# A change to a kernel

A Trainium2 kernel in Tile. Each change is traced through the code before it is run; then its result is given, and at the end why.

## The inputs

From the reference program:

~~~python
D_MODEL = 1024
BATCH = 1
SEQ = 512
DEPTH = 1
GRID_W = 64
N_MEM = 256
HEAD_DIM = 64
NA_HEADS = 6
NA_WIDTH = NA_HEADS * HEAD_DIM
NA_WIN_ROWS = 8
NA_WIN_COLS = 16
RW_HEADS = 6
RW_WIDTH = RW_HEADS * HEAD_DIM
DECAY_LORA = 64
AAA_LORA = 64
GATE_LORA = 128
MEM_HEADS = 4
MEM_WIDTH = MEM_HEADS * HEAD_DIM
N_BRANCH = 3
N_EXPERTS = 16
EC_CAPACITY = 2
EXPERT_FF = 2 * D_MODEL
RMS_EPS = 1e-6
GN_EPS = 64e-5
IN_WIDTHS = (NA_WIDTH, NA_WIDTH, NA_WIDTH, RW_WIDTH, RW_WIDTH, RW_WIDTH, DECAY_LORA, AAA_LORA, GATE_LORA, MEM_WIDTH, D_MODEL, D_MODEL, D_MODEL)
D_IN = sum(IN_WIDTHS)
CHUNK = 64
MIX_A_WIDTH = D_MODEL // 2
MIX_B_WIDTH = D_MODEL - MIX_A_WIDTH
A_GROUPS = 8
A_GROUP_DIM = MIX_A_WIDTH // A_GROUPS
A_BLOCK = 128
B_HEADS = 8
B_HEAD_DIM = MIX_B_WIDTH // B_HEADS
B_LEFT_CHUNKS = 8
B_BAND = (B_LEFT_CHUNKS + 1) * CHUNK
REL_CLIP = 128
PEER_HEADS = 8
PEER_NKEYS = 128
PEER_EXPERTS = PEER_NKEYS * PEER_NKEYS
PEER_QDIM = 256
PEER_HALF = PEER_QDIM // 2
EPS = 1e-6
def setup_inputs(seed=0):
    out = dict(first_inputs(seed))
    for name, value in second_inputs(seed + 1).items():
        if name != "x":
            out[name + "_2"] = value
    return out
def setup_inputs(seed=0):
    import zlib
    import numpy as np
    out = dict(_drawn_inputs(seed))
    spreads = {}
    factors = {'norm_mix_g': 3.11,
     'norm_mem_g': 8.0,
     'na_rpb': 5.493,
     'rw_mu_w': 7.635,
     'rw_w2': 2.843,
     'rw_a0': 3.193,
     'rw_k_k': 27.675,
     'rw_k_a': 4.714,
     'rw_ln_g': 23.326,
     'rw_ln_b': 18.137,
     'norm_ffn_g': 3.375,
     'ln_mix_g_2': 3.97,
     'gmlp_norm_g_2': 20.282,
     'q_norm_g_2': 8.0,
     'k_norm_g_2': 8.0,
     'rel_bias_2': 24.149,
     'ln_ffn_g_2': 64.0,
     'gmlp_b_s_2': 3.545}
    for name, (base, spread) in spreads.items():
        noise = np.random.default_rng([zlib.crc32(name.encode()), seed]).standard_normal(out[name].shape)
        drawn = base * np.exp(spread * noise) if base else spread * noise
        out[name] = jnp.asarray(drawn.astype(out[name].dtype))
    for name, factor in factors.items():
        out[name] = (out[name] * factor).astype(out[name].dtype)
    return out
~~~

## The kernel

This version passes the check below. Parts that the changes do not touch are left out, as marked.

~~~python
import numpy as np
import concourse.bass as bass
import concourse.tile as tile
from concourse import mybir
F32 = mybir.dt.float32
I32 = mybir.dt.int32
U32 = mybir.dt.uint32
F32R = mybir.dt.float32r
AF = mybir.ActivationFunctionType
OP = mybir.AluOpType
AX = mybir.AxisListType
PSUM = bass.MemoryType.PSUM
DRAM = bass.MemoryType.DRAM
NEG = -1e30
# ... lines 15 to 21 left out
def consts():
# ... lines 23 to 35 left out
    for d in range(2):
        for l in (4, 5):
# ... lines 38 to 40 left out
            lm.append(lo if d == 0 else up)
# ... lines 42 to 59 left out
    for name, keys in (("con", glob), ("conc", mixc), ("cona", [k for k in parts if k not in glob + mixc])):
        cols, n = [], 0
        for k in keys:
            v = np.asarray(parts[k], np.float32)
            CON[k] = (name, n, n + v.shape[1])
            n += v.shape[1]
# ... lines 66 to 71 stand in the diff
    L = lambda n: f[n][0]
    d["x"] = f["x"][0]
    d["xp"] = np.ascontiguousarray(f["x"][0].reshape(8, 64, 1024).transpose(1, 0, 2).reshape(512, 1024))
    d["mem"] = f["mem"][0]
    cols, n = [], 0
    def vec(name, v):
# ... lines 78 to 80 left out
        cols.append(v)
    fm = lambda v: v.reshape(-1, 128).T
    vec("g_mem", fm(L("norm_mem_g")))
    vec("mu", np.concatenate([fm(L("rw_mu_rkv")[e, j]) for e in range(2) for j in range(3)], 1))
    vec("mu_wa", np.stack([np.concatenate([L("rw_mu_w")[e], L("rw_mu_a")[e]]) for e in range(2)], 1))
    vec("a0", np.concatenate([fm(L("rw_a0")[e]) for e in range(2)], 1))
    vec("k_k", fm(L("rw_k_k")))
    vec("k_a", fm(L("rw_k_a")))
    vec("r_k", fm(L("rw_r_k").reshape(-1)))
    vec("ln_g", fm(L("rw_ln_g")))
    vec("ln_b", fm(L("rw_ln_b")))
    vec("qn", np.concatenate([L("q_norm_g_2")] * 2)[:, None])
    vec("kn", np.concatenate([L("k_norm_g_2")] * 2)[:, None])
# ... lines 94 to 100 stand in the diff
    c = np.arange(64)
    st = np.clip(c - 8, 0, 48)
    rpb = L("na_rpb")
    blocks = []
    for qt, (k0, k1) in enumerate(NAW):
# ... lines 106 to 112 left out
        blocks.append(np.where(ok[None], rpb[:, ro, co], np.float32(NEG)))
    d["nab"] = np.ascontiguousarray(np.concatenate(blocks, 2).astype(np.float32))
    d["w_mem_kv"] = L("w_mem_kv")
    for b in ("na", "rw", "mem"):
        d["w_b_" + b] = L("w_branch_" + b)
    d["w_out"] = L("w_out")
# ... lines 119 to 128 stand in the diff
    i, j = np.arange(128)[:, None], np.arange(128)[None, :]
    b0 = np.where((j // 64 > i // 64)[None], np.float32(NEG), rb[:, np.clip(i - j, -128, 128) + 128])
# ... lines 131 to 156 stand in the diff
                tc.tile_pool(name="dram", bufs=1, space=DRAM) as dr:
            self.cp, self.dr = cp, dr
            self.cons = {"con": cp.tile([128, I["con"].shape[1]], F32, name="con")}
            nc.sync.dma_start(self.cons["con"], I["con"])
            self.vecs = cp.tile([128, I["vecs"].shape[1]], F32, name="vecs")
            nc.sync.dma_start(self.vecs, I["vecs"])
            self.C = lambda n: self.cons[CON[n][0]][:, CON[n][1]:CON[n][2]]
            self.V = lambda n, i=0, w=1: self.vecs[:, VEC[n][0] + i:VEC[n][0] + i + w]
# ... lines 165 to 198 stand in the diff
        nc.vector.tensor_scalar(r, r, EPS, None, op0=OP.add)
        self.rsq(r)
    def split_T(self, xn, t, hh, hl):
# ... lines 202 to 209 left out
    def rsq(self, t):
        h = self.C("mhalf")
# ... lines 212 to 214 left out
    def to_T(self, psum, ptag, src, n, dst, g=None):
        nc = self.nc
        for k in range(8):
            ps = psum.tile([128, 512], F32, name="tp", tag=ptag)
            for t in range(n):
                nc.tensor.transpose(ps[:, t * 128:(t + 1) * 128], src[:, t, k * 128:(k + 1) * 128], self.ident)
            if g is None:
                nc.scalar.copy(dst[:, k, :], ps[:, :n * 128])
            elif k % 2:
                nc.scalar.activation(dst[:, k, :], ps[:, :n * 128], AF.Copy, scale=self.V(g, k))
            else:
                nc.vector.tensor_scalar(dst[:, k, :], ps[:, :n * 128], self.V(g, k), None, op0=OP.mult)
    def softmax(self, pool, s, w, tag, wt=None):
        nc = self.nc
        nm = pool.tile([128, 1], F32, name="nm", bufs=4)
        nc.vector.tensor_reduce(nm, s, axis=AX.X, op=OP.max, negate=True)
        p = pool.tile([128, wt or w], F32, name="p_" + tag, bufs=3)[:, :w]
# ... lines 232 to 237 left out
    def phase_a(self):
        tc, nc, I, V, C = self.tc, self.nc, self.I, self.V, self.C
        X = self.X
        Xf = X.rearrange("p a b -> p (a b)")
        self.Y = Xf[:, 0:1536].rearrange("p (h t) -> p h t", h=3)
        self.B = Xf[:, 1536:3072].rearrange("p (h t) -> p h t", h=3)
        self.ym = Xf[:, 3072:4096].rearrange("p (h t) -> p h t", h=2)
        self.th_d = self.dr.tile([35, 128, 512], F32, name="th_d")
        with tc.tile_pool(name="a1", bufs=1) as a1:
            self.a1 = a1
            self.aps = tc.alloc_tile_pool(name="awp", bufs=2, space=PSUM)
            a2 = tc.alloc_tile_pool(name="a2", bufs=1)
            self.a2p = a2
            with tc.tile_pool(name="ar", bufs=1, side="right") as ar, \
                    tc.tile_pool(name="arp", bufs=2, space=PSUM, side="right") as arp:
                self.ar, self.arp = ar, arp
                for t in range(4):
                    nc.sync.dma_start(X[:, t, :], I["xp"][t * 128:t * 128 + 128])
                self.load_cona(a1)
                self.hh = ar.tile([128, 8, 512], F32R, name="hh")
                self.hl = ar.tile([128, 8, 512], F32R, name="hl")
                with tc.tile_pool(name="a0", bufs=1) as a0:
                    gA = self.brow(a0, 4, "gA", nc.scalar)
                    rs = a0.tile([128, 4], F32, name="rs")
                    for t in range(4):
                        xn = a0.tile([128, 1024], F32, name="xn", bufs=2)
                        self.rms(X[:, t, :], rs[:, t:t + 1], xn)
                        nc.vector.scalar_tensor_tensor(xn, X[:, t, :], rs[:, t:t + 1], gA, op0=OP.mult, op1=OP.mult)
                        self.split_T(xn, t, self.hh, self.hl)
                    self.a_rw_proj(a0)
                with tc.tile_pool(name="aw", bufs=1) as self.aw:
# ... lines 269 to 271 left out
            with tc.tile_pool(name="mg", bufs=1, reuse_waits="tile") as mgp, \
                    tc.tile_pool(name="amj", bufs=2, space=PSUM, side="right") as self.arp:
                self.mg = mgp.tile([128, 8, 512], F32, name="mg")
                with tc.tile_pool(name="as", bufs=1, side="right", reuse_waits="tile") as self.a_s:
                    with tc.tile_pool(name="an", bufs=1, side="right", reuse_waits="tile") as self.aw:
                        self.a_na_load()
                        self.a_na()
                    with tc.tile_pool(name="am", bufs=1, reuse_waits="tile") as self.aw:
                        self.a_rwout()
                        self.a_mem()
                    with tc.tile_pool(name="ag", bufs=1, reuse_waits="tile") as self.aw:
                        self.a_merge("rw", 8, 3, self.zrw, True)
                        self.a_merge("na", 0, 3, self.yna, False)
                        self.a_merge("mem", 16, 2, self.ym, False)
                with tc.tile_pool(name="ao", bufs=1, side="right", reuse_waits="tile") as self.aw:
                    self.a_out()
            self.aps.release()
    def pj(self, name="pj"):
        return self.arp.tile([128, 512], F32, name=name, tag="pj")
    def proj_blocks(self, b0, evacs, eng=None, src=None):
# ... lines 292 to 302 stand in the diff
                for l, r in ((wh, self.hh), (wh, self.hl), (wl, self.hh)):
                    nc.tensor.matmul(p, l[:, k, :], r[:, k, :], start=(i == 0), stop=(i == 23))
                    i += 1
            ev(p)
    def a_side_proj(self):
        nc, ar = self.nc, self.ar
        def ev(p, f):
            th = ar.tile([128, 512], F32, name="th", bufs=2)
# ... lines 311 to 317 left out
        self.proj_blocks(0, [lambda p, f=f: ev(p, f) for f in range(9)])
        self.proj_blocks(20, [lambda p, f=f: ev(p, f) for f in range(20, 46)])
    def a_na_load(self):
        nc, I, a = self.nc, self.I, self.a_s
        self.yna = a.tile([128, 3, 512], F32, name="yna")
# ... lines 323 to 333 left out
    def a_rw_proj(self, a0):
        nc, I, V, C, a1, a2 = self.nc, self.I, self.V, self.C, self.a1, self.a2p
# ... lines 336 to 346 left out
        def ev(p):
            nc.scalar.activation(nat(self.sg), per(p), AF.Tanh, scale=0.5)
            nc.vector.tensor_scalar(self.sg, self.sg, 0.5, 0.5, op0=OP.mult, op1=OP.add)
        self.proj_blocks(9, [lambda p, i=i: nc.scalar.copy(nat(P[:, i, 1:513]), per(p)) for i in range(9)] +
                         [lambda p: nc.scalar.copy(nat(lat[:, 1:513]), per(p)), ev], eng=nc.vector)
# ... lines 352 to 358 left out
        for d in range(2):
# ... lines 360 to 366 left out
            self.tw.append(tw)
            self.dl.append(dl)
# ... lines 369 to 371 left out
        for hp in range(3):
            nc.vector.tensor_scalar(self.br[:, hp, :], C("bo"), V("r_k", hp), None, op0=OP.mult)
    def a_na(self):
        nc, I, a, ps = self.nc, self.I, self.aw, self.aps
        for hp in range(3):
            nb = [a.tile([128, 1280], F32, name="nab", bufs=2) for _ in range(2)]
            for r in range(2):
                nc.sync.dma_start(nb[r], I["nab"][2 * hp + r])
            off = 0
            for qt, (k0, k1) in enumerate(NAW):
                n = k1 - k0
                po = ps.tile([128, 128], F32, name="po", tag="rc")
                for r in range(2):
# ... lines 385 to 389 left out
                    nc.vector.scalar_tensor_tensor(s[:, :n * 128], p[:, :n * 128], 0.125, nb[r][:, off:off + n * 128],
# ... lines 391 to 397 left out
                    for j in range(n):
                        h = 2 * hp + r
                        nc.tensor.matmul(po[rows, :], self.nv[:, k0 + j, h * 64:h * 64 + 64],
# ... lines 401 to 407 stand in the diff
        nc.sync.dma_start(mm, I["mem"].rearrange("(t p) d -> p t d", p=128))
        rs = a.tile([128, 2], F32, name="rs_m")
# ... lines 410 to 428 left out
        for hp in range(2):
            po = self.pj("pom")
            for r in range(2):
# ... lines 432 to 442 left out
                    nc.scalar.copy(pT[:, :, qt * 128:qt * 128 + 128], pt[:, :256].rearrange("p (j t) -> p j t", j=2))
                h = 2 * hp + r
# ... lines 445 to 451 stand in the diff
        nc.sync.dma_start(wb[:, :nk, :], I["w_b_" + name].rearrange("(k p) c -> p k c", p=128))
        for f in range(8):
# ... lines 454 to 464 left out
    def a_rwkv(self):
# ... lines 466 to 470 left out
        W = {}
# ... lines 472 to 480 left out
    def wt(self, name, bufs=1):
# ... lines 482 to 484 left out
    def rw_window(self, d, w):
        nc, V, C, aw = self.nc, self.V, self.C, self.aw
# ... lines 487 to 497 left out
        lw = self.wt("lw")
        nc.scalar.activation(lw, pz, AF.Tanh, scale=0.5)
        nc.gpsimd.tensor_scalar(lw, lw, 0.5 * DEC, 0.5 * DEC, op0=OP.mult, op1=OP.add)
        tri = C("tri")
# ... lines 502 to 504 left out
        E = self.wt("E")
# ... lines 506 to 509 left out
        Ei = self.wt("Ei")
# ... lines 511 to 514 left out
        Ee = self.wt("Ee")
        nc.scalar.activation(Ee, pe, AF.Exp)
        pv = self.rp("pv")
        for hp in range(3):
            nc.tensor.matmul(pv[:, hp, :], self.a2[64:128, d, hp * 128:(hp + 1) * 128], self.dl[d][64:128, t0:t0 + 128],
                             start=True, stop=True)
        av = self.wt("av")
        for hp in range(3):
            nc.scalar.activation(av[:, hp, :], pv[:, hp, :], AF.Tanh, scale=0.5, bias=self.a0h[:, d * 3 + hp:d * 3 + hp + 1])
        nc.gpsimd.tensor_scalar(av, av, 0.5, 0.5, op0=OP.mult, op1=OP.add)
        sq = self.wt("sq")
        kk = self.wt("kk")
# ... lines 527 to 531 left out
        for hp in range(3):
            nc.tensor.matmul(pnf[:, 2 * hp:2 * hp + 2], sq[:, hp, :], C("hsel"), start=True, stop=True)
# ... lines 534 to 542 left out
        for hp in range(3):
            nc.tensor.matmul(pn[:, hp, :], C("hbc")[0:6, hp * 128:hp * 128 + 128], nrt, start=True, stop=True)
        nc.vector.tensor_mul(kk, kk, pn)
        AR = aw.tile([128, 3, 2, 2, 64], F32, name="AR", bufs=2)
# ... lines 547 to 550 left out
        bt = aw.tile([128, 3, 2, 64], F32, name="bt")
        for c in range(2):
            nc.vector.tensor_mul(bt[:, :, 1 - c, :], c4(kk)[:, :, c, :], c4(Ei)[:, :, c, :])
        sk = self.wt("sk")
# ... lines 555 to 557 left out
        kt = self.wt("kt")
# ... lines 559 to 563 left out
        Bw = self.B[:, :, t0:t0 + 128]
        if ("B", w) not in self.seen:
            self.seen.add(("B", w))
# ... lines 567 to 570 left out
        KB = aw.tile([128, 2, 3, 128], F32, name="KB", bufs=2)
        UV = aw.tile([128, 2, 3, 128], F32, name="UV", bufs=2)
        for src, dst in ((kt, KB), (v, UV)):
            pt = self.rp("pt")
            for hp in range(3):
                nc.tensor.transpose(pt[:, hp, :], src[:, hp, :], self.ident)
            for c in range(2):
                nc.scalar.copy(dst[c * 64:c * 64 + 64, c], pt[c * 64:c * 64 + 64])
# ... lines 579 to 585 left out
        A = aw.tile([128, 2, 2, 3, 2, 64], F32, name="A", bufs=2)
# ... lines 587 to 597 left out
    def rw_inv(self, W):
        nc, C, aw = self.nc, self.C, self.aw
        A, d = W["A"], W["d"]
# ... lines 601 to 603 left out
        TT = aw.tile([128, 6, 64], F32, name="TT", bufs=3)
        Q = aw.tile([128, 6, 64], F32, name="Q", bufs=2)
        MT = lambda h, o: A[o:o + 64, 1 - o // 64, h // 3, h % 3, 0, :]
# ... lines 607 to 613 left out
        for o in (0, 64):
            m = A[o:o + 64, 1 - o // 64].rearrange("p r h a t -> p (r h) a t")[:, :, 0, :]
            (nc.vector, nc.gpsimd)[o // 64].tensor_mul(Q[o:o + 64], m, bm[o:o + 64][:, None, :].to_broadcast([64, 6, 64]))
        Mc = aw.tile([128, 6, 16], F32, name="Mc", bufs=2)
        nc.vector.tensor_reduce(Mc, Q.rearrange("p h (b t) -> p h t b", b=4), axis=AX.X, op=OP.add)
        T6 = aw.tile([128, 6, 16], F32, name="T6", bufs=2)
        nc.gpsimd.tensor_copy(T6, C("i16")[:, None, :].to_broadcast([128, 6, 16]))
        us = list(range(15)) if d == 0 else list(range(15, 0, -1))
        for g in range(3):
            Mx = aw.tile([128, 5, 96], F32, name="Mx", bufs=2)
            for i, uu in enumerate(us[5 * g:5 * g + 5]):
                nc.scalar.activation(Mx[:, i, :], Mc.rearrange("p h t -> p (h t)"), AF.Copy, scale=C("i16")[:, uu:uu + 1])
            pR = self.aps.tile([128, 5, 6, 16], F32, name="pR", tag="inv")
            nc.tensor.matmul(pR.rearrange("p u h t -> p (u h t)"), C("b16"), Mx.rearrange("p u m -> p (u m)"), start=True, stop=True)
# ... lines 628 to 635 left out
        p = mm6(of(TT), lambda h, o: C("i64")[o:o + 64])
# ... lines 637 to 649 left out
    def rw_chunk(self, d, W, c, first, last):
        nc, C, aw = self.nc, self.C, self.aw
        o, oc = (1 - c) * 64, c * 64
        A, UV, KB, AR, TT = W["A"], W["UV"], W["KB"], W["AR"], W["TT"]
        if not first:
# ... lines 655 to 657 left out
            bd = self.wt("bd")
            nc.gpsimd.tensor_mul(bd, m2.unsqueeze(2).to_broadcast([128, 3, 128]),
                                 C("bo")[:, None, :].to_broadcast([128, 3, 128]))
            Sn = self.wt(f"Sn{d}")
            nc.vector.tensor_mul(Sn, Sc, bd)
        pu = self.rp("pu", "rc")
        for hp in range(3):
            if not first:
                nc.tensor.matmul(pu[o:o + 64, hp, :], AR[:, hp, c, 0, :], Sn[:, hp, :], start=True, stop=False)
            for rr in range(2):
                nc.tensor.matmul(pu[o:o + 64, hp, rr * 64:rr * 64 + 64], A[oc:oc + 64, c, rr, hp, 0, :],
                                 UV[oc:oc + 64, c, hp, rr * 64:rr * 64 + 64], start=first, stop=(first or rr == 1))
        Xt = self.wt("Xt", 2)
# ... lines 671 to 677 left out
        if not last:
# ... lines 679 to 681 left out
            Sc = self.wt(f"Sc{d}")
# ... lines 683 to 687 left out
        py = self.aps.tile([128, 3, 64], F32, name="py", tag="rc")
        for hp in range(3):
            if not first:
                nc.tensor.matmul(py[:, hp, :], Sn[:, hp, :], AR[:, hp, c, 1, :], start=True, stop=False)
            for rr in range(2):
                nc.tensor.matmul(py[rr * 64:rr * 64 + 64, hp, :], UV[:, c, hp, rr * 64:rr * 64 + 64],
                                 A[:, c, rr, hp, 1, :], start=first, stop=True)
# ... lines 695 to 701 left out
    def a_rwout(self):
        nc, I, V, C, a = self.nc, self.I, self.V, self.C, self.aw
# ... lines 704 to 709 left out
        for hp in range(3):
            pc = self.pj("pc")
            nc.tensor.matmul(pc, C("ctr"), self.Y[:, hp, :], start=True, stop=True)
# ... lines 713 to 716 left out
            for t in range(4):
                nc.tensor.matmul(pn[:, t, 0:2], y2[:, t * 128:t * 128 + 128], C("hsel"), start=True, stop=True)
# ... lines 719 to 725 left out
        for hp in range(3):
            pv = self.pj("pvar")
            nc.tensor.matmul(pv, C("hbc")[0:6, hp * 128:hp * 128 + 128], sT, start=True, stop=True)
            y = yc[:, hp, :]
            nc.vector.tensor_mul(y, y, pv)
            nc.vector.tensor_scalar(y, y, V("ln_g", hp), V("ln_b", hp), op0=OP.mult, op1=OP.add)
            nc.gpsimd.tensor_add(y, y, self.B[:, hp, :])
# ... lines 733 to 739 stand in the diff
            pp = [[self.aps.tile([128, 512], F32, name="pout", tag=self.out_tags[h]) for h in range(2)] for t in range(2)]
            for k in range(8):
                w = a.tile([128, 1024], F32, name="wo", bufs=3)
                nc.sync.dma_start(w, src[k * 128:k * 128 + 128])
                wh, wl = self.split(a, "wo", w, [128, 1024], bufs=3)
                mh, ml = mhl[k]
                for t in range(2):
                    ts = slice((2 * half + t) * 128, (2 * half + t) * 128 + 128)
                    for h in range(2):
                        hs = slice(h * 512, h * 512 + 512)
                        for i, (l, r) in enumerate(((mh, wh), (mh, wl), (ml, wh))):
# ... lines 751 to 754 left out
    def a_out(self):
        self.out_tags = ("rw", "inv")
        nc, I, a = self.nc, self.I, self.aw
        mhl = [self.split(a, "mg", self.mg[:, k, :], [128, 512], bufs=8) for k in range(8)]
        xs = []
        for t in range(4):
            xr = a.tile([128, 1024], F32, name="xr", bufs=2)
            nc.sync.dma_start(xr, I["x"][t * 128:t * 128 + 128])
            xs.append(xr)
        self.out_proj(I["w_out"], mhl, lambda t, hs, p: nc.vector.scalar_tensor_tensor(self.X[:, t, hs], p, 0.5, xs[t][:, hs],
# ... lines 765 to 769 left out
    def phase_b(self):
        tc, nc, I, V, C, X = self.tc, self.nc, self.I, self.V, self.C, self.X
        h_d = self.dr.tile([512, 1024], F32, name="h_d")
        with tc.tile_pool(name="b1", bufs=1, reuse_waits="tile") as b1:
            tvp = b1.tile([128, 8], F32, name="tvp")
            idf = b1.tile([128, 8], F32, name="idf")
            idi = b1.tile([128, 8], I32, name="idi")
            with tc.tile_pool(name="bs", bufs=1, reuse_waits="tile") as bs, \
                    tc.tile_pool(name="bps", bufs=2, space=PSUM, reuse_waits="tile") as ps:
# ... lines 779 to 784 left out
                for t in range(4):
                    h2 = bs.tile([128, 1024], F32, name="h2", bufs=4)
                    rs, nm, sm = (st[:, t, i:i + 1] for i in range(3))
                    self.rms(X[:, t, :], rs, h2)
                    nc.vector.scalar_tensor_tensor(h2, X[:, t, :], rs, gB, op0=OP.mult, op1=OP.mult)
# ... lines 790 to 798 left out
                    nc.vector.tensor_reduce(nm, pl[:, t, :], axis=AX.X, op=OP.max, negate=True)
# ... lines 800 to 821 left out
                nc.tensor.transpose(pt[:, 0, :], tv, self.ident[0:16, 0:16])
                nc.tensor.transpose(pt[:, 1, :], tif, self.ident[0:16, 0:16])
                for o in (0, 64):
# ... lines 825 to 832 stand in the diff
                    xe = bw.tile([128, 1024], F32, name="xe")
                    nc.gpsimd.indirect_dma_start(out=xe, out_offset=None, in_=h_d,
                                                 in_offset=bass.IndirectOffsetOnAxis(ap=idi[:, p:p + 1], axis=0))
# ... lines 836 to 840 left out
                        nc.scalar.copy(xT[:, 4 * g:4 * g + 4, :], pt)
                    oh = bw.tile([128, 512], F32, name="oh")
# ... lines 843 to 855 stand in the diff
                            for k in range(8):
                                for e in range(2):
                                    nc.tensor.matmul(dst[e * 64:e * 64 + 64], xT[:, k, e * 64:e * 64 + 64], ww[e][:, k, :],
# ... lines 859 to 865 left out
                        aT = bw.tile([128, 4, 128], F32, name="aT")
                        nc.scalar.copy(aT, pt)
                        for h in range(2):
                            for k in range(4):
                                for e in range(2):
                                    nc.tensor.matmul(pd[h][e * 64:e * 64 + 64], aT[:, k, e * 64:e * 64 + 64],
                                                     wd[e][:, k, h * 512:h * 512 + 512], start=(c == 0 and k == 0),
                                                     stop=(c == 3 and k == 3))
                    yes = []
                    for h in range(2):
                        ye = bw.tile([128, 512], F32, name=f"ye{h}")
                        nc.scalar.activation(ye, pd[h], AF.Copy, scale=tvp[:, p:p + 1])
                        yes.append(ye)
                    for t in range(4):
                        for h in range(2):
# ... lines 881 to 883 left out
                            xs = X[:, t, h * 512:h * 512 + 512]
                            nc.vector.tensor_add(xs, xs, po)
    def phase_c(self):
        tc, nc, I, V, C, X = self.tc, self.nc, self.I, self.V, self.C, self.X
        with tc.tile_pool(name="c1", bufs=1) as c1, tc.tile_pool(name="cps", bufs=2, space=PSUM) as ps, \
                tc.tile_pool(name="cpj", bufs=2, space=PSUM, side="right") as self.arp:
            self.aps = ps
            self.load_cona(c1, "conc")
            ah = c1.tile([128, 8, 512], F32R, name="ah")
            al = c1.tile([128, 8, 512], F32R, name="al")
            q, kk = (c1.tile([128, 4, 512], F32, name="b" + n) for n in "qk")
            bv = c1.tile([128, 4, 512], F32, name="bv")
            with tc.tile_pool(name="c2", bufs=1, side="right") as c2:
                self.ar = c2
                with tc.tile_pool(name="cn", bufs=1) as cn:
                    self.c_norm(cn, c2)
                with tc.tile_pool(name="cg", bufs=1, reuse_waits="tile") as cg:
                    self.c_qk(cg, q, kk)
                    self.tok_proj(cg, 16, bv)
                    self.c_attn(c1, q, kk, bv, ah, al)
                    self.c_gmlp(cg, ah, al)
            with tc.tile_pool(name="c3", bufs=1, side="right", reuse_waits="tile") as self.aw:
                mhl = [(ah[:, k, :], al[:, k, :]) for k in range(8)]
                self.out_tags = ("sc", "tr")
                self.out_proj(I["w_out2"], mhl, lambda t, hs, p: nc.vector.tensor_add(X[:, t, hs], X[:, t, hs], p))
    def c_norm(self, cn, c2):
        nc, V, X = self.nc, self.V, self.X
# ... lines 911 to 915 left out
        for t in range(4):
            x, (r1, r2, sq) = X[:, t, :], (st[:, t, i:i + 1] for i in range(3))
# ... lines 918 to 923 left out
            nc.vector.tensor_scalar(r2, r2, sq, EPS, op0=OP.mult, op1=OP.add)
            self.rsq(r2)
# ... lines 926 to 932 stand in the diff
        self.proj_blocks(b0, [lambda p, f=f: nc.scalar.activation(vT[:, f, :], p, func) for f in range(4)], src=self.I["w_in2"])
        for t in range(4):
# ... lines 935 to 937 left out
            (nc.vector.tensor_copy if t % 2 else nc.scalar.copy)(dst[:, t, :], p)
    def c_qk(self, c1, q, kk):
        nc, I, V, C, ps, c2 = self.nc, self.I, self.V, self.C, self.aps, self.ar
        for c0, g, dst in ((8, "qn", q), (12, "kn", kk)):
            ss = c1.tile([128, 4, 8], F32, name="ss", bufs=2)
            def ev(p, f):
                nc.vector.tensor_copy(dst[:, f, :], p)
                sq = c1.tile([128, 512], F32, name="bsq", bufs=2)
                nc.scalar.activation(sq, p, AF.Square, scale=0.125)
                pn = ps.tile([128, 4, 2], F32, name="pn", tag="po")
                for t in range(4):
                    nc.tensor.matmul(pn[:, t, :], sq[:, t * 128:t * 128 + 128], C("hsel"), start=True, stop=True)
                nc.vector.tensor_scalar(ss[:, :, 2 * f:2 * f + 2], pn, EPS, None, op0=OP.add)
            self.proj_blocks(c0, [lambda p, f=f: ev(p, f) for f in range(4)], eng=nc.vector, src=I["w_in2"])
# ... lines 952 to 955 left out
            sT = c1.tile([8, 512], F32, name="sT")
            nc.vector.tensor_copy(sT, pt[0:8].rearrange("p t i -> p (t i)"))
            for f in range(4):
                p = ps.tile([128, 512], F32, name="pnb", tag="po")
                nc.tensor.matmul(p, C("hbc8")[0:8, f * 128:f * 128 + 128], sT, start=True, stop=True)
                nc.vector.scalar_tensor_tensor(dst[:, f, :], dst[:, f, :], V(g), p, op0=OP.mult, op1=OP.mult)
    def c_gmlp(self, c1, ah, al):
        nc, I, C = self.nc, self.I, self.C
        vv = c1.tile([128, 4, 512], F32, name="vv")
        gv = c1.tile([128, 512], F32, name="gv")
        nc.sync.dma_start(gv, I["gn_v"].to_broadcast([128, 512]))
        gws = c1.tile([128, 8, 128], F32, name="gws")
        nc.sync.dma_start(gws, I["gws"])
        nc.gpsimd.memset(gws[64:128, :, 0:64], 0.0)
        gbs = c1.tile([128, 4, 128], F32, name="gbs")
        for g in range(8):
            nc.sync.dma_start(gbs[(g % 2) * 64:(g % 2) * 64 + 64, g // 2, :], I["gbs"][g:g + 1, :].to_broadcast([64, 128]))
        mv = c1.tile([128, 4], F32, name="mv")
        self.tok_proj(c1, 4, vv, AF.Gelu_apprx_tanh)
        for t in range(4):
            jk = c1.tile([128, 512], F32, name="at")
# ... lines 977 to 982 left out
        uT = c1.tile([128, 4, 512], F32, name="uT")
        self.proj_blocks(0, [lambda p, f=f: nc.scalar.activation(uT[:, f, :], p, AF.Gelu_apprx_tanh) for f in range(4)],
                         src=I["w_in2"])
        for f in range(4):
# ... lines 987 to 992 left out
            at = c1.tile([128, 512], F32, name="at")
            nc.vector.tensor_add(at.rearrange("p (n i) -> p n i", n=4), p.rearrange("p (n i) -> p n i", n=4),
                                 gbs[:, f:f + 1, :].to_broadcast([128, 4, 128]))
# ... lines 996 to 1002 stand in the diff
            relb = c1.tile([128, 2, 256], F32, name="relb", bufs=2)
            nc.sync.dma_start(relb, I["relb"][:, 2 * f:2 * f + 2, :])
            for t in range(4):
                n = t + 1
                po = ps.tile([128, 128], F32, name="po", tag="po")
                for r in range(2):
# ... lines 1009 to 1012 left out
                    s = c1.tile([128, 512], F32, name="bs", bufs=3)
# ... lines 1014 to 1019 left out
                    pr = self.softmax(c1, s[:, :n * 128], n * 128, "b", 512)
# ... lines 1021 to 1023 left out
                    pT = c1.tile([128, 512], F32, name="bpt", bufs=3)
                    nc.scalar.copy(pT[:, :n * 128], pt[:, :n * 128])
                    for j in range(n):
                        nc.tensor.matmul(po[rows, :], bv[:, j, h * 64:h * 64 + 64], pT[:, j * 128:j * 128 + 128],
                                         start=(j == 0), stop=(j == n - 1))
# ... lines 1029 to 1038 stand in the diff
        lo = pool.tile(shape, F32R, name=name + "l", bufs=bufs)
        if hi_eng is None:
            nc.scalar.copy(hi, src)
        else:
            hi_eng.tensor_copy(hi, src)
        (eng or nc.vector).tensor_sub(lo, src, hi)
        return hi, lo
    def phase_d(self):
        tc, nc, I, V, C, X = self.tc, self.nc, self.I, self.V, self.C, self.X
        ND, LA, NB, GL = 384, 33, 4, 5
        x_d = self.x_d
        self.w_d = self.dr.tile([32, 128, ND, 4], F32, name="w_d")
        with tc.tile_pool(name="d1", bufs=1) as d1, tc.tile_pool(name="hps", bufs=2, space=PSUM) as hps:
            hh = d1.tile([128, 8, 512], F32R, name="hTh")
            hl = d1.tile([128, 8, 512], F32R, name="hTl")
# ... lines 1054 to 1060 stand in the diff
            def h_step(s):
                u = d1.tile([128, 8, 128], F32, name="uraw", bufs=3)
                nc.sync.dma_start(u.rearrange("p k e -> p (k e)"), I["put"][s])
                uh, ul = self.split(d1, "u", u, [128, 8, 128], eng=nc.gpsimd)
# ... lines 1065 to 1070 left out
                G = d1.tile([128, ND], F32, name="G", bufs=LA + 1)
                nc.scalar.activation(G, p, AF.Gelu_apprx_tanh)
                return G
            with tc.tile_pool(name="dk", bufs=1) as dk, tc.tile_pool(name="kps", bufs=3, space=PSUM) as ps:
                self.ei = dk.tile([128, 4, 128], F32, name="ei")
                self.gt = dk.tile([128, 4, 128], F32, name="gt")
                self.arp = ps
                with tc.tile_pool(name="dn", bufs=1) as dn:
                    self.d_norm(dn, hh, hl, x3, h3)
                with tc.tile_pool(name="dq", bufs=1, reuse_waits="tile") as dq:
                    self.d_query(dq, ps, hh, hl)
                with tc.tile_pool(name="dt", bufs=1, reuse_waits="tile") as dt:
                    for t in range(3):
                        self.d_gates(dt, ps, t)
                    Gs = {s: h_step(s) for s in range(LA)}
            def gather(tab, q):
# ... lines 1087 to 1093 stand in the diff
                ug = {}
                cost = [2 if s + LA < 128 else 1 for s in range(128)]
                done = lambda s: min(256, 260 * sum(cost[:s]) // sum(cost))
                def dot(q):
# ... lines 1098 to 1103 left out
                    else:
                        nc.vector.scalar_tensor_tensor(x3, u, hv[:, q - 128:q - 127], x3, op0=OP.mult, op1=OP.add)
                pY = [[yps.tile([128, 512], F32, name=f"pY{t}{h}") for h in range(2)] for t in range(3)]
# ... lines 1107 to 1113 stand in the diff
                        vh, vl = self.split(dg, "v", vr, [128, 1024], bufs=3)
                        A = dg.tile([128, ND], F32, name="A", bufs=2)
                        nc.vector.tensor_mul(A, Gs.pop(s), wb[:, :, s % NB])
                        ah, al = self.split(dg, "a", A, [128, ND], bufs=3)
                        for t in range(3):
                            for h in range(2):
                                n = 0
                                for l, r in ((ah, vh), (ah, vl), (al, vh)):
# ... lines 1122 to 1126 left out
                        for q in range(done(s), done(s + 1)):
                            ug[q] = gather(I["pu"] if q < 128 else I["pv"], q)
# ... lines 1129 to 1132 left out
                nc.sync.dma_start(self.out[384:512, :], x3)
# ... lines 1134 to 1139 left out
    def d_norm(self, dq, hh, hl, x3, h3):
        nc, I, X, C = self.nc, self.I, self.X, self.C
        gG = self.brow(dq, 2, "gG")
        nc.sync.dma_start(self.x_d.rearrange("(t p) d -> p t d", p=128), X)
        nc.gpsimd.tensor_copy(x3, X[:, 3, :])
        rs = dq.tile([128, 4], F32, name="rs")
        for t in range(4):
            h4 = h3 if t == 3 else dq.tile([128, 1024], F32, name="h4", bufs=2)
            self.rms(X[:, t, :], rs[:, t:t + 1], h4)
            nc.vector.scalar_tensor_tensor(h4, X[:, t, :], rs[:, t:t + 1], gG, op0=OP.mult, op1=OP.mult)
            self.split_T(h4, t, hh, hl)
    def d_query(self, dq, ps, hh, hl):
        nc, I, X, C = self.nc, self.I, self.X, self.C
        sub = dq.tile([128, 16, 128], F32, name="sub")
        nc.sync.dma_start(sub, I["subk"])
        best = dq.tile([128, 4, 8, 16], F32, name="best")
        for g in range(8):
# ... lines 1157 to 1164 stand in the diff
                for k in range(8):
                    for l, r in ((wh, hh), (wh, hl), (wl, hh)):
                        nc.tensor.matmul(p, l[:, k, :], r[:, k, :], start=(n == 0), stop=(n == 23))
                        n += 1
                nc.scalar.copy(qT[:, j, :], p)
            st = dq.tile([128, 4, 2, 16], F32, name="st", bufs=2)
            it = dq.tile([128, 4, 2, 16], F32, name="it", bufs=2)
            for half in range(2):
# ... lines 1173 to 1177 left out
                sc = dq.tile([128, 2, 2, 128], F32, name="sc", bufs=2)
                nc.scalar.copy(sc, p)
                for t in range(2):
                    for j in range(2):
                        self.top16(dq, sc[:, t, j, :], st[:, 2 * half + t, j, :], it[:, 2 * half + t, j, :], 128)
            cd = dq.tile([128, 4, NCAND], F32, name="cd", bufs=2)
            ci = dq.tile([128, 4, NCAND], F32, name="ci", bufs=2)
            i1 = dq.tile([128, 4, 16], F32, name="i1", bufs=2)
            nc.gpsimd.tensor_scalar(i1, it[:, :, 0, :], 128.0, None, op0=OP.mult)
            for a, b2, dst, eng in ((st[:, :, 0, :], st[:, :, 1, :], cd, nc.vector), (i1, it[:, :, 1, :], ci, nc.gpsimd)):
                o = 0
                for i in range(8):
                    n = 16 // (i + 1)
                    eng.tensor_add(dst[:, :, o:o + n], b2[:, :, 0:n], a[:, :, i:i + 1].to_broadcast([128, 4, n]))
                    o += n
                eng.tensor_add(dst[:, :, o:o + 8], a[:, :, 8:16], b2[:, :, 0:1].to_broadcast([128, 4, 8]))
            pos = dq.tile([128, 4, 16], F32, name="pos", bufs=2)
            for t in range(4):
                self.top16(dq, cd[:, t, :], best[:, t, g, :], pos[:, t, :], NCAND)
            for t in range(4):
                for k in range(16):
                    eq = dq.tile([128, NCAND], F32, name="eq", bufs=2)
# ... lines 1200 to 1206 stand in the diff
        nc.scalar.activation(g3, g3, AF.Exp)
        sm = dq.tile([128, 32], F32, name="smg")
        nc.vector.tensor_reduce(sm, g3, axis=AX.X, op=OP.add)
# ... lines 1210 to 1212 left out
    def d_gates(self, dt, ps, t):
        nc, C = self.nc, self.C
        e_i = dt.tile([128, 128], I32, name="e_i")
        a_i = dt.tile([128, 2, 128], I32, name="a_i")
        f_i = dt.tile([128, 2, 128], F32, name="f_i")
        nc.vector.tensor_copy(e_i, self.ei[:, t, :])
        nc.vector.tensor_scalar(a_i[:, 0, :], e_i, 7, None, op0=OP.logical_shift_right)
        nc.vector.tensor_scalar(a_i[:, 1, :], e_i, 127, None, op0=OP.bitwise_and)
        nc.vector.tensor_copy(f_i, a_i)
        p = ps.tile([128, 3, 128], F32, name="ptr", tag="tr")
        for j, src in enumerate((f_i[:, 0, :], f_i[:, 1, :], self.gt[:, t, :])):
            nc.tensor.transpose(p[:, j, :], src, self.ident)
# ... lines 1225 to 1228 left out
        io = C("iota")[:, 0:128]
# ... lines 1230 to 1261 left out
def kernel(**inputs):
# ... lines 1263 to 1267 left out
    for name, a in lay.items():
        arrays[f"in_{name}_dram"] = a
        aps[name] = nc.dram_tensor(f"in_{name}_dram", a.shape, mybir.dt.from_np(a.dtype), kind="ExternalInput").ap()
# ... lines 1271 to 1274 left out
    return r.results[0]["out_0_dram"].reshape(1, 512, 1024)
~~~

## The check

Each version is built for the chip and then run in the instruction-level simulator with its race detector on. The run must end, and the outputs must be finite and agree with the reference within bounds. A version can fail by a data race, a semaphore race, a deadlock, NaN or inf, wrong values, a read of memory that it has not written, or a refusal by the build. The simulator fills memory that was never written with NaN and refuses most reads of bytes that still belong to an earlier tile. Tile gives a tile its slot at its first write; tiles of one tag take their slots in the order in which the code first writes them, while other ready work may be reordered; a deadlock over slots is found when the kernel is built. The race detector takes semaphore waits and drains, with what follows from them, as order. Queue order serves between TensorE's matmuls and transposes, except in the row-tile case below; on another engine it does not order a compute instruction's write after an earlier compute instruction's read, whatever the distance. It also counts as data races, when nothing orders them, two engines on one PSUM bank and 32-partition quadrant, reads included; two matmuls from different row tiles of one tiling mode into one bank and quadrant; and two Pool instructions in which different Q7 cores both read or both write the same 16 partitions, the cores being counted from each operand's start partition. A wait on an engine's compute instruction covers its earlier compute instructions. Most reads of SBUF or PSUM bytes last written under another tensor's name are refused, padding included.

## Change 1, to the kernel above

~~~diff
--- before.py
+++ after.py
@@ -66,6 +66,8 @@
             cols.append(v)
         out[name] = np.ascontiguousarray(np.concatenate(cols, 1))
     return out
+def kblocks(w):
+    return np.ascontiguousarray(w.reshape(8, 128, -1, 128).transpose(2, 1, 0, 3).reshape(-1, 128, 1024))
 def layout(a):
     d = {}
     f = {k: np.asarray(v) for k, v in a.items()}
@@ -94,7 +96,7 @@
     vec("relc", np.broadcast_to(L("rel_bias_2")[:, 256][None, :], (128, 8)))
     d["vecs"] = np.ascontiguousarray(np.concatenate(cols, 1))
     d.update(consts())
-    d["w_in"] = L("w_in")
+    d["w_in"] = kblocks(L("w_in"))
     d["w2"] = np.ascontiguousarray(np.concatenate([L("rw_w2"), L("rw_w0")[:, None, :]], 1).transpose(1, 0, 2))
     d["a2"] = np.ascontiguousarray(L("rw_a2").transpose(1, 0, 2))
     d["g2"] = L("rw_g2")
@@ -119,10 +121,10 @@
     d["rows"] = np.stack([L("norm_ffn_g"), f["norm_final_g"], L("ln_ffn_g_2"), L("ln_mix_g_2"), L("norm_mix_g")])
     d["gn_v"] = L("gmlp_norm_g_2")[None, :]
     d["w_router"] = L("w_router")
-    d["wg"] = L("w_exp_gate")
-    d["wu"] = L("w_exp_up")
-    d["wd"] = L("w_exp_down")
-    d["w_in2"] = L("w_in_2")
+    for n, src in (("wg", "w_exp_gate"), ("wu", "w_exp_up")):
+        d[n] = np.ascontiguousarray(L(src).reshape(16, 8, 128, 4, 512).transpose(0, 3, 2, 1, 4).reshape(16, 4, 128, 4096))
+    d["wd"] = np.ascontiguousarray(L("w_exp_down").reshape(16, 4, 4, 128, 1024).transpose(0, 1, 3, 2, 4).reshape(16, 4, 128, 4096))
+    d["w_in2"] = kblocks(L("w_in_2"))
     d["gws"] = np.ascontiguousarray(L("gmlp_w_s_2").transpose(2, 0, 1))
     d["gbs"] = L("gmlp_b_s_2")
     rb = L("rel_bias_2")
@@ -131,26 +133,16 @@
     b1 = rb[:, np.clip(i - j + 128, -128, 128) + 128]
     d["relb"] = np.ascontiguousarray(np.concatenate([b1, b0], 2).transpose(1, 0, 2).astype(np.float32))
     d["w_out2"] = L("w_out_2")
-    d["w_q"] = L("peer_w_query_2")
+    d["w_q"] = kblocks(L("peer_w_query_2"))
     d["subk"] = np.ascontiguousarray(L("peer_sub_keys_2").transpose(3, 0, 1, 2).reshape(128, 16, 128))
     d["pu"] = L("peer_u_2")
     d["put"] = np.ascontiguousarray(d["pu"].reshape(128, 128, 8, 128).transpose(1, 3, 2, 0).reshape(128, 128, 1024))
-    d["pv"] = L("peer_v_2")
+    d["pv"] = np.ascontiguousarray(L("peer_v_2").reshape(128, 128, 1024).transpose(1, 0, 2).reshape(16384, 1024))
     return d
 NAW = [(0, 2), (0, 3), (1, 4), (2, 4)]
 class K:
-    def __init__(self, tc, I, out, stop=None, dbg=None, start=None):
+    def __init__(self, tc, I, out):
         self.tc, self.nc, self.I, self.out = tc, tc.nc, I, out
-        self.stop, self.dbg, self.start = stop, dbg or {}, start
-    def dump(self, name, tile_, pat=None, **kw):
-        if name in self.dbg:
-            dst = self.dbg[name]
-            if pat:
-                dst = dst.rearrange(pat, **kw)
-            self.nc.sync.dma_start(dst, tile_)
-    def dumpk(self, name, k, tile_):
-        if name in self.dbg:
-            self.nc.sync.dma_start(self.dbg[name][:, k, :], tile_)
     def run(self):
         tc, nc, I = self.tc, self.nc, self.I
         with tc.tile_pool(name="const", bufs=1) as cp, \
@@ -165,34 +157,18 @@
             self.ident = self.C("ident")
             self.x_d = dr.tile([512, 1024], F32, name="x_d")
             self.X = cp.tile([128, 4, 1024], F32, name="X")
-            if self.start in (None, "A"):
-                self.phase_a()
-                self.dump("x1", self.X, "(t p) d -> p t d", p=128)
-            else:
-                nc.sync.dma_start(self.X, I["xs"].rearrange("(t p) d -> p t d", p=128))
-            if self.stop == "A":
-                return
-            if self.start in (None, "A", "B"):
-                with tc.tile_pool(name="ringb", bufs=8, side="right", reuse_waits="tile") as self.ring:
-                    self.phase_b()
-                self.dump("x2", self.X, "(t p) d -> p t d", p=128)
-            if self.stop == "B":
-                return
-            if self.start in (None, "A", "B", "C"):
-                self.phase_c()
-                self.dump("x4", self.X, "(t p) d -> p t d", p=128)
-            if self.stop == "C":
-                return
+            self.phase_a()
+            with tc.tile_pool(name="ringb", bufs=9, side="right", reuse_waits="tile") as self.ring:
+                self.phase_b()
+            self.phase_c()
             self.phase_d()
     def load_cona(self, pool, n="cona"):
         self.cons[n] = pool.tile([128, self.I[n].shape[1]], F32, name=n)
         self.nc.sync.dma_start(self.cons[n], self.I[n])
-    def wtile(self):
-        return self.ring.tile([128, 4096], F32, name="wt", tag="wt")
-    def load_cols(self, src, c0, w, q=None):
-        t = self.wtile()[:, :8 * w].rearrange("p (k c) -> p k c", k=8)
-        (q or self.nc.sync).dma_start(t, src[:, c0:c0 + w].rearrange("(k p) c -> p k c", p=128))
-        return t
+    def ring_load(self, src, k):
+        t = self.ring.tile([128, 4096], F32, name="wt")
+        self.nc.sync.dma_start(t, src)
+        return t.rearrange("p (k c) -> p k c", k=k)
     def rms(self, x, r, junk):
         nc = self.nc
         nc.scalar.activation(junk, x, AF.Square, scale=1.0 / 32.0, accum_out=r)
@@ -292,11 +268,11 @@
         nc, I, ar = self.nc, self.I, self.ar
         for n, ev in enumerate(evacs):
             if n % 2 == 0:
-                wid = min(2, len(evacs) - n) * 128
-                w = ar.tile([128, 8, 256], F32, name="wraw", bufs=2)
-                c0 = (b0 + n) * 128
-                nc.sync.dma_start(w[:, :, :wid], (I["w_in"] if src is None else src)[:, c0:c0 + wid].rearrange("(k p) c -> p k c", p=128))
-            wh, wl = self.split(ar, "w", w[:, :, (n % 2) * 128:(n % 2) * 128 + 128], [128, 8, 128], eng=eng or (nc.gpsimd, nc.vector)[n % 2])
+                nb = min(2, len(evacs) - n)
+                w = ar.tile([128, 2, 8, 128], F32, name="wraw", bufs=2)
+                nc.sync.dma_start(w[:, :nb].rearrange("p b k c -> p b (k c)"),
+                                  (I["w_in"] if src is None else src)[b0 + n:b0 + n + nb].rearrange("b p c -> p b c"))
+            wh, wl = self.split(ar, "w", w[:, n % 2], [128, 8, 128], eng=eng or (nc.gpsimd, nc.vector)[n % 2])
             p = self.pj()
             i = 0
             for k in range(8):
@@ -401,7 +377,6 @@
                                          pT[:, j * 128:j * 128 + 128], start=(j == 0), stop=(j == n - 1))
                 nc.vector.tensor_copy(self.yna[:, hp, qt * 128:qt * 128 + 128], po)
                 off += n * 128
-        self.dump("yna", self.yna)
     def a_mem(self):
         nc, I, a, ps = self.nc, self.I, self.aw, self.aps
         mm = a.tile([128, 2, 1024], F32, name="memx")
@@ -445,7 +420,6 @@
                 for j in range(2):
                     nc.tensor.matmul(po[rows, :], mv[:, j, h * 64:h * 64 + 64], pT[:, j, :], start=(j == 0), stop=(j == 1))
             nc.vector.tensor_copy(self.ym[:, hp, :], po)
-        self.dump("ymem", self.ym)
     def a_merge(self, name, f0, nk, y, first):
         nc, I, aw = self.nc, self.I, self.aw
         wb = aw.tile([128, 3, 1024], F32, name="wb", bufs=2)
@@ -733,7 +707,6 @@
             pg = self.pj("pg")
             nc.tensor.matmul(pg, g2[:, hp * 128:hp * 128 + 128], self.sg, start=True, stop=True)
             nc.vector.tensor_mul(z[:, hp, :], y, pg)
-        self.dump("yrw", z)
     def out_proj(self, src, mhl, evac):
         nc, a = self.nc, self.aw
         for half in range(2):
@@ -825,8 +798,6 @@
                     nc.vector.tensor_copy(tvp[o:o + 64], pt[o:o + 64, 0, o // 64::2])
                     nc.vector.tensor_copy(idf[o:o + 64], pt[o:o + 64, 1, o // 64::2])
                 nc.vector.tensor_copy(idi, idf)
-                self.dump("tvp", tvp)
-                self.dump("idf", idf)
             with tc.tile_pool(name="bw", bufs=2, reuse_waits="tile") as bw, \
                     tc.tile_pool(name="cps", bufs=1, space=PSUM, reuse_waits="tile") as ps:
                 for p in range(8):
@@ -843,13 +814,8 @@
                     nc.vector.tensor_scalar(oh, C("iota"), idf[:, p:p + 1], None, op0=OP.is_equal)
                     pd = [ps.tile([128, 512], F32, name=f"pd{h}", tag="d", bufs=2) for h in range(2)]
                     for c in range(4):
-                        wg = [self.load_cols(I["wg"][2 * p + e], c * 512, 512) for e in range(2)]
-                        wu = [self.load_cols(I["wu"][2 * p + e], c * 512, 512) for e in range(2)]
-                        wd = []
-                        for e in range(2):
-                            t = self.wtile().rearrange("p (k c) -> p k c", k=4)
-                            nc.sync.dma_start(t, I["wd"][2 * p + e, c * 512:(c + 1) * 512].rearrange("(k p) c -> p k c", p=128))
-                            wd.append(t)
+                        wg, wu, wd = ([self.ring_load(I[n][2 * p + e, c], k) for e in range(2)]
+                                      for n, k in (("wg", 8), ("wu", 8), ("wd", 4)))
                         pg = ps.tile([128, 512], F32, name="pg", tag="g", bufs=2)
                         pu = ps.tile([128, 512], F32, name="pu", tag="u", bufs=2)
                         for dst, ww in ((pg, wg), (pu, wu)):
@@ -926,7 +892,6 @@
             nc.vector.tensor_scalar(x, xg, r1, None, op0=OP.mult)
             nc.vector.scalar_tensor_tensor(xn, x, r2, gM, op0=OP.mult, op1=OP.mult)
             self.split_T(xn, t, self.hh, self.hl)
-        self.dump("x3", X, "(t p) d -> p t d", p=128)
     def tok_proj(self, pool, b0, dst, func=AF.Copy):
         nc = self.nc
         vT = pool.tile([128, 4, 512], F32, name="vT", tag="uT")
@@ -996,7 +961,6 @@
             nc.gpsimd.tensor_mul(at, at, uT[:, f, :])
             nc.scalar.copy(ah[:, f, :], at)
             nc.vector.tensor_sub(al[:, f, :], at, ah[:, f, :])
-            self.dumpk("aT", f, at)
     def c_attn(self, c1, q, kk, bv, ah, al):
         nc, I, V, ps = self.nc, self.I, self.V, self.aps
         for f in range(4):
@@ -1029,10 +993,8 @@
                 ts = slice(t * 128, t * 128 + 128)
                 nc.scalar.copy(ah[:, 4 + f, ts], po)
                 nc.vector.tensor_sub(al[:, 4 + f, ts], po, ah[:, 4 + f, ts])
-            if "bT" in self.dbg:
                 bt = c1.tile([128, 512], F32, name="btd")
                 nc.vector.tensor_add(bt, ah[:, 4 + f, :], al[:, 4 + f, :])
-                self.dumpk("bT", f, bt)
     def split(self, pool, name, src, shape, bufs=2, eng=None, hi_eng=None):
         nc = self.nc
         hi = pool.tile(shape, F32R, name=name + "h", bufs=bufs)
@@ -1054,7 +1016,7 @@
             x3 = d1.tile([128, 1024], F32, name="x3")
             h3 = d1.tile([128, 1024], F32, name="h3")
             hv = d1.tile([128, 128], F32, name="hv")
-            self.eix = d1.tile([128, 128], I32, name="eix")
+            self.eix = [d1.tile([128, 128], I32, name=f"eix{i}") for i in range(2)]
             self.g3 = d1.tile([128, 128], F32, name="g3")
             self.one = d1.tile([128, 1], F32, name="one")
             nc.gpsimd.memset(self.one, 1.0)
@@ -1087,7 +1049,7 @@
                 i = q % 6
                 u = X[:, i, :] if i < 4 else xg[:, i - 4, :]
                 nc.gpsimd.indirect_dma_start(out=u, out_offset=None, in_=tab,
-                                             in_offset=bass.IndirectOffsetOnAxis(ap=self.eix[:, q % 128:q % 128 + 1], axis=0))
+                                             in_offset=bass.IndirectOffsetOnAxis(ap=self.eix[q // 128][:, q % 128:q % 128 + 1], axis=0))
                 return u
             with tc.tile_pool(name="dg", bufs=1) as dg, tc.tile_pool(name="yps", bufs=1, space=PSUM) as yps:
                 xg = dg.tile([128, 2, 1024], F32, name="xg")
@@ -1107,7 +1069,7 @@
                 with tc.manual_schedule(engines={mybir.EngineType.DVE}):
                     for s in range(128):
                         vr = dg.tile([128, 1024], F32, name="vraw", bufs=3)
-                        nc.sync.dma_start(vr, I["pv"].rearrange("(i j) d -> i j d", j=128)[:, s, :])
+                        nc.sync.dma_start(vr, I["pv"][s * 128:s * 128 + 128, :])
                         if s % NB == 0:
                             wb = dg.tile([128, ND, NB], F32, name="wb", bufs=2)
                             nc.sync.dma_start(wb, self.w_d[s // NB])
@@ -1157,8 +1119,7 @@
             qT = dq.tile([128, 2, 512], F32, name="qT", bufs=2)
             for j in range(2):
                 w = dq.tile([128, 8, 128], F32, name="wq", bufs=3)
-                c0 = (2 * g + j) * 128
-                nc.sync.dma_start(w, I["w_q"][:, c0:c0 + 128].rearrange("(k p) c -> p k c", p=128))
+                nc.sync.dma_start(w.rearrange("p k c -> p (k c)"), I["w_q"][2 * g + j])
                 wh, wl = self.split(dq, "wq", w, [128, 8, 128], bufs=1, eng=nc.gpsimd)
                 p = ps.tile([128, 512], F32, name="pj", tag="pj")
                 n = 0
@@ -1200,7 +1161,13 @@
                     nc.vector.scalar_tensor_tensor(eq, C("iota")[:, 0:NCAND], pos[:, t, k:k + 1], ci[:, t, :],
                                                    op0=OP.is_equal, op1=OP.mult,
                                                    accum_out=self.ei[:, t, g * 16 + k:g * 16 + k + 1])
-        nc.vector.tensor_copy(self.eix, self.ei[:, 3, :])
+        eu, ev = self.eix
+        nc.vector.tensor_copy(eu, self.ei[:, 3, :])
+        hi = dq.tile([128, 128], I32, name="ehi")
+        nc.vector.tensor_scalar(hi, eu, 7, None, op0=OP.logical_shift_right)
+        nc.vector.tensor_scalar(ev, eu, 127, None, op0=OP.bitwise_and)
+        nc.vector.tensor_scalar(ev, ev, 7, None, op0=OP.logical_shift_left)
+        nc.vector.tensor_add(ev, ev, hi)
         bf = best.rearrange("p t h k -> p (t h) k")
         g3 = self.gt.rearrange("p t (h k) -> p (t h) k", h=8)
         nc.vector.tensor_sub(g3, bf, bf[:, :, 0:1].to_broadcast([128, 32, 16]))
~~~

### Trace

1. The hunks, in order.
- `kblocks`: new host helper, `[1024, N]` to `[N/128, 128, 1024]`.
- `w_in`, `w_in2`, `w_q` go through `kblocks`. `wg`, `wu`, `wd` become `[16, 4, 128, 4096]`. `pv` rows are permuted.
- `K.__init__` loses `stop`, `dbg`, `start`; `dump` and `dumpk` go with their calls.
- `run`: phases are unconditional; pool `ringb` goes from `bufs=8` to `bufs=9`.
- `wtile` and `load_cols` give way to `ring_load`, tile name `wt`.
- `proj_blocks`: `wraw` goes from `[128, 8, 256]` to `[128, 2, 8, 128]`, with a new source index.
- `phase_b`: six `ring_load` calls per `c`.
- `c_attn`: `if "bT" in self.dbg:` is removed, two of its body lines stay (`btd`, pool `c1`, one VectorE add reading `ah`, `al`).
- `phase_d`: `eix` becomes two I32 tiles; `gather` picks `eix[q // 128]`; `vraw` loads a contiguous block.
- `d_query`: new `wq` source; new tile `ehi` and four VectorE ops that fill `ev`.

2. Does `kblocks` match its readers? `reshape(8, 128, -1, 128)` has dims (k, p, b, c); the transpose gives (b, p, k, c). So `new[b][p][k*128+c] = w[k*128+p, b*128+c]`, the element the old `"(k p) c -> p k c"` put at `[p, k, c]`. `D_IN` = 6·384 + 64 + 64 + 128 + 256 + 3072 = 5888 = 46 blocks, and `range(20, 46)` ends at block 45. For `proj_blocks(9, ...)` with 11 evacuations: n=0 loads blocks 9, 10; n=1 reads `w[:, 1]` = block 10; n=10 has nb=1, loads block 19 into `w[:, :1]` and reads `w[:, 0]`. The unwritten half is never read. `wraw` stays 8 KiB. `w_q[2*g+j]` runs 0..15, with 8·256/128 = 16 blocks. The indices agree.

3. Expert weights. `wg` reshaped is (e, k, p, c, j), transposed (e, c, p, k, j): `[e, c]` viewed with k=8 gives `w[k*128+p, c*512+j]`, as `load_cols` did. `wd` reshaped is (e, c, k, p, d), transposed (e, c, p, k, d): row `c*512+k*128+p`, viewed with k=4 as `[128, 4, 1024]`. The generator is unpacked at once, so the write order is wg0, wg1, wu0, wu1, wd0, wd1 as before. One trip holds six tiles against nine slots; the seventh to ninth writes take free slots, and the tenth waits on wg0 of trip 0, whose matmuls need only earlier loads. No cycle forms.

4. Does the ninth slot fit? The ring is 9·16 = 144 KiB. The Trainium skill, page "SBUF — State Buffer", gives about 208 KiB usable per partition. `X` takes 16 KiB. The printed `bw` tiles at two slots: `xe` 8, `xT` 8 (eight blocks of 128), `oh` 4, `aT` 4, `ye0` and `ye1` 8, so 32 KiB. That makes 192 KiB before `con`, `vecs` and the tiles of lines 859 to 865. In the earlier stage `h2` takes 16 KiB, giving 176 KiB plus unprinted tiles. The widths of `con` and those tiles are left out, so the total cannot be formed; about 16 KiB remain for them.

5. The permuted `pv`. `new[j*128+i] = old[i*128+j]`. The old load read `old[i*128+s]` into partition i; the new `[s*128 : s*128+128]` reads the same rows, up to row 16383 at s=127. The gather needs old row e at `(e&127)*128 + (e>>7)`. For e=0: 0. For e=300: `hi`=2, `ev`=44, shifted 5632, sum 5634 = 44·128+2. For e=16383: 16256+127 = 16383, in bounds. The Trainium skill, page "VectorE: DVE Perf Modes", says integer operands are converted to fp32 and exact only below 2^24; 16383 is far below. The shift amounts are 7, under 32. All operands are I32 SBUF tiles from partition 0. `hi` and `ev` are each written from `eu` before their first read, and the same-engine read-after-write pairs are tile dependencies for which Tile places the semaphores. In `gather`, q<128 pairs `pu` with `eix[0]` and q in 128..255 pairs `pv` with `eix[1]`; `done` caps at 256, so `q // 128` is at most 1.

6. Where do the two surviving lines of `c_attn` now sit? The removed `if` was indented 12 spaces, in `for f`, after `for t`. Its body is indented 16, the level of `nc.scalar.copy(ah[:, 4 + f, ts], po)`. With the `if` gone, `bt = c1.tile([128, 512], F32, name="btd")` and `nc.vector.tensor_add(bt, ah[:, 4 + f, :], al[:, 4 + f, :])` become the tail of `for t in range(4)`. In the passing version they ran only under `dbg`.

7. Who has written what the add reads? It reads columns 0:512 of plane `4+f` of `ah` and `al`. The trip writes only `ts = slice(t*128, t*128+128)`. At f=0, t=0: columns 0:128 of plane 4 are written, 128:512 are not. At t=1: 0:256 written. At t=2: 0:384. Only t=3 reads a complete plane. The same repeats for planes 5, 6, 7. Is there an earlier writer? `ah` and `al` are created in `phase_c`; `c_norm`, `c_qk` and `tok_proj` are not handed them; `c_gmlp` runs after `c_attn` and writes `ah[:, f, :]` for f in 0..3 only. So the add at f=0, t=0 is the first reader of `ah[:, 4, 128:512]`, and their writers come later in program order, which makes them wait for this read, never the reverse.

8. What do those bytes hold? Pool `c1` opens after `phase_a` and `phase_b` have released their pools, whose tiles covered most of SBUF, among them `a1`, `a2`, `b1`, `bs`, `bw` on the default side. `ah` starts after `conc`, and plane 4 lies 8 KiB into it. Those bytes were last written under another tile's name, and the check refuses such a read. Were any of them untouched, the read would be of never-written memory, the same class. The exact addresses are not printed.

9. Legality and neighbours of the add. Two F32R SBUF inputs at partition 0, F32 output; the Trainium skill does not say that a VectorE read of float32r is barred. Its VectorE neighbour `tensor_sub(al[...])` is a producer that Tile tracks; the next trip's ScalarE copy into `ah` is a tracked write after read. `btd` has one slot, rewritten 16 times in order, and adds 2 KiB to `c1`.

10. Removed blocks. The `dump` calls issued DMAs only under `dbg`; no wait leaves with them. The call to `K` in `kernel` is in lines left out.

11. Weighing. The layout and index changes close in steps 2, 3 and 5. A refusal for space from the ninth ring slot would come first, at the build, but it is only possible: the printed tiles leave room. The read in step 7 happens on every schedule, at f=0, t=0 of `c_attn`. The forecast is that the build succeeds and the simulator stops at `tensor_add(bt, ah[:, 4 + f, :], al[:, 4 + f, :])`, reading columns 128:512 that `ah` and `al` have not yet written.

Verdict before the run: it reads memory that it has not written, or goes out of bounds (chance of passing: 10 in 100).

### Result

The version read memory that it had not written, or went out of bounds.

~~~text
RuntimeError: Attempt to read data for sbuf tensor ah_9217 (id: 1263) accessed memory that's potentially conflicting with
  - xeT_8532 (line 807, 
~~~

## Trying a fix

Steps 6 to 8 found this fault. The message, cut after "line 807, ", names ah_9217, the first input of the `btd` add, and xeT_8532, an earlier tile whose bytes it still holds. A repair must remove the two orphaned debug lines, whose result nothing reads.

~~~diff
--- before.py
+++ after.py
@@ -994,6 +994,4 @@
                 nc.scalar.copy(ah[:, 4 + f, ts], po)
                 nc.vector.tensor_sub(al[:, 4 + f, ts], po, ah[:, 4 + f, ts])
-                bt = c1.tile([128, 512], F32, name="btd")
-                nc.vector.tensor_add(bt, ah[:, 4 + f, :], al[:, 4 + f, :])
     def split(self, pool, name, src, shape, bufs=2, eng=None, hi_eng=None):
         nc = self.nc
~~~

With the add gone, no printed line of `c_attn` reads a plane of `ah` beyond the columns `ts` just written, and `out_proj` reads planes 4 to 7 only after all four trips. `c1` gives back 2 KiB. The build already passed with nine ring slots, so space is settled. What remains is `phase_d`, which the failed run never reached: the permuted `pv` and the integer index operations, whose arithmetic closed in step 5. Chance of passing: 85 in 100.

The patched version passed the check.

The run confirms that the read of another tile's bytes is gone; the patched version was not run on a chip. The patch cures the fault by deleting the reader, and gives up only a debug sum. "Must remove" is too strict: by the code, dedenting both lines out of `for t` would also mend it, since the plane is then full before the read (not run). "What remains is `phase_d`" is too narrow: in `phase_c`, `c_gmlp`, which loads `w_in2` in its new layout, and `out_proj` also follow the add in program order, and the failed run had compared no outputs. No run tested the layout hunks alone.

## Why change 1 failed

The deciding rule is the check's own: most reads of SBUF or PSUM bytes last written under another tensor's name are refused. The message does not name the reading instruction; the repair confirms that it was the add. Before the change, the `if` protected these lines twice: they ran only under `dbg`, and after the `t` loop had filled the plane.

On a chip the stale sum would land in `bt`, which nothing reads, so by the code the output would be unharmed and only the checker objects (not run).

The trace in hindsight. Step 7 decided it, resting on the indentation found in step 6; both hold. Step 4 rested on left-out lines for `con` and the tiles before `aT`; the build succeeded, so the ninth `ringb` slot fits. Step 8 guessed the earlier owner without addresses; the message names `xeT_8532` for at least some of the bytes, so those held another tile's data rather than untouched memory. Step 9 left a VectorE read of float32r open; the passing kernel already makes one in the same loop, in `nc.vector.tensor_sub(al[:, 4 + f, ts], po, ah[:, 4 + f, ts])`. Step 10 rested on the unprinted call to `K`, and the run shows no fault there. The patched version differs from the failing one only by the two deleted lines, so it passed with the layouts and indices of steps 2, 3 and 5 in place.

To carry over. When an `if` is removed from a Python kernel, check whether its body lines went with it and which loop their indentation now joins. Then compare the range they read with all that has been written by that point, on the first trip and on each later one.
